# A change to a kernel

A Trainium2 kernel in Tile for eight cores. Each change is traced through the code before it is run; then its result is given, and at the end why.

## The inputs

From the reference program:

~~~python
D_MODEL = 2048
BATCH = 1
SEQ = 256
DEPTH = 2
N_MIXERS = 2
N_CONV_LAYERS = (DEPTH + 1) // 2
N_RWKV_LAYERS = DEPTH // 2
CONV_WIDTH = 3
HEAD_SIZE = 64
N_HEADS = D_MODEL // HEAD_SIZE
D_DECAY_LORA = 96
D_AAA_LORA = 96
D_GATE_LORA = 256
D_FF = 5632
RMS_EPS = 1e-6
GN_EPS = 64e-5
L2_EPS = 1e-12
kernel_name = "hybrid_shortconv_rwkv7_convffn"
_first_inputs = setup_float32
_narrow_inputs = setup_float32
~~~

The reference program's inputs, by name, type and shape, before any split over the cores:

~~~text
x: bfloat16 [1, 256, 2048]
norm_g: bfloat16 [2, 4, 2048]
sc_w_in: bfloat16 [1, 2048, 6144]
sc_conv: bfloat16 [1, 3, 2048]
sc_w_out: bfloat16 [1, 2048, 2048]
rw_mu: bfloat16 [1, 6, 2048]
rw_wr: bfloat16 [1, 2048, 2048]
rw_wk: bfloat16 [1, 2048, 2048]
rw_wv: bfloat16 [1, 2048, 2048]
rw_wo: bfloat16 [1, 2048, 2048]
rw_w0: bfloat16 [1, 2048]
rw_w1: bfloat16 [1, 2048, 96]
rw_w2: bfloat16 [1, 96, 2048]
rw_a0: bfloat16 [1, 2048]
rw_a1: bfloat16 [1, 2048, 96]
rw_a2: bfloat16 [1, 96, 2048]
rw_g1: bfloat16 [1, 2048, 256]
rw_g2: bfloat16 [1, 256, 2048]
rw_kk: bfloat16 [1, 2048]
rw_ka: bfloat16 [1, 2048]
rw_rk: bfloat16 [1, 32, 64]
rw_gn_g: bfloat16 [1, 2048]
rw_gn_b: bfloat16 [1, 2048]
ffn_w_up: bfloat16 [2, 2048, 11264]
ffn_conv: bfloat16 [2, 3, 11264]
ffn_conv_b: bfloat16 [2, 11264]
ffn_w_down: bfloat16 [2, 5632, 2048]
~~~

## The kernel

This version passes the check below. Parts that the changes do not touch are left out, as marked.

~~~python
from concourse import mybir
import concourse.bass as bass
ALU = mybir.AluOpType
AF = mybir.ActivationFunctionType
BF = mybir.dt.bfloat16
F32 = mybir.dt.float32
I32 = mybir.dt.int32
AXX = mybir.AxisListType.X
G = [list(range(8))]
AX = ("core_a", "core_b", "hbm")
D = 2048
KD = 16
FL = 704
DEC = -0.6065306597126334
def input_shard_spec():
    v = (None, AX)
    col = (None, None, AX)
    row = (None, AX, None)
    return {
        "sc_conv": col, "sc_w_out": row,
        "rw_wr": col, "rw_wk": col, "rw_wv": col, "rw_wo": row,
        "rw_w0": v, "rw_w2": col, "rw_a0": v, "rw_a2": col, "rw_g2": col,
        "rw_kk": v, "rw_ka": v, "rw_rk": row, "rw_gn_g": v, "rw_gn_b": v,
        "ffn_w_down": row,
    }
class Plan:
    def __init__(self):
        self.clk, self.ready, self.used, self.last = {}, {}, {}, {}
        self.dma, self.xch = 4.4, 0.0
        self.bulk = [False, False]
        self.cols = {}
    @staticmethod
    def key(ap):
        return getattr(getattr(ap, "tensor", None), "name", None)
    def start(self, op):
        t = self.clk.get(op.eng, 0.0)
        for k in op.reads:
            e, te = self.ready.get(k, (None, 0.0))
            t = max(t, te + (0.06 if e != op.eng else 0.0))
        return max(t, self.used.get(op.out, 0.0))
    def commit(self, op):
# ... lines 42 to 54 left out
    def __init__(self, plan, eng, fn, a, k, out, reads, cost, lat):
        self.plan, self.eng, self.fn, self.a, self.k = plan, eng, fn, a, k
        self.out, self.reads, self.cost, self.lat = out, reads, cost, lat
    def emit(self):
        self.fn(*self.a, **self.k)
        self.plan.commit(self)
def is_ap(x):
    return hasattr(x, "tensor") and hasattr(x, "ap")
def free_size(ap):
    n = 1
    for d in list(ap.shape)[1:]:
        n *= d
    return n
class Eng:
    def __init__(self, plan, eng, name, lazy):
        self._p, self._e, self._n, self._lazy = plan, eng, name, lazy
    def __getattr__(self, f):
# ... lines 72 to 74 left out
        def call(*a, **k):
            out = k["out"] if "out" in k else a[0]
            reads = [x for x in [*a, *k.values()] if is_ap(x) and x is not out]
            n = free_size(out)
            if f == "tensor_reduce":
# ... lines 80 to 86 left out
            elif self._n == "DVE":
                fast = 1.0
                if all(x.dtype == BF and self._p.key(x)[:3] not in ("mm_", "ax_") for x in [out, *reads]):
                    fast = {"tensor_tensor": 2.0, "tensor_copy": 4.0, "tensor_scalar": 4.0, "memset": 4.0}.get(f, 1.0)
                c, l = 0.07 + n / 960.0 / fast, 0.08
            else:
                c, l = 0.1 + n / 500.0, 0.1
            op = Op(self._p, self._n, fn, a, k, self._p.key(out), [self._p.key(x) for x in reads], c, l)
# ... lines 95 to 98 left out
def kernel(tc, ins, outs):
    nc = tc.nc
    plan = Plan()
    engs = ((nc.vector, "DVE"), (nc.scalar, "ACT"), (nc.gpsimd, "POOL"), (nc.tensor, "PE"))
    V, S, P, T = (Eng(plan, e, n, False) for e, n in engs)
    v, s_, p_, t_ = (Eng(plan, e, n, True) for e, n in engs)
    out = outs[0]
    pid = nc.sync.partition_id()
    from contextlib import ExitStack
    ET = mybir.EngineType
    with ExitStack() as es:
        const = es.enter_context(tc.sbuf_pool(name="const", bufs=1))
        wts = es.enter_context(tc.sbuf_pool(name="wts", bufs=1))
        acts = es.enter_context(tc.sbuf_pool(name="acts", bufs=1))
        ex = es.enter_context(tc.sbuf_pool(name="ex", bufs=2))
        wk = es.enter_context(tc.sbuf_pool(name="wk", bufs=2))
        sm = es.enter_context(tc.sbuf_pool(name="sm", bufs=2))
        dr = es.enter_context(tc.tile_pool(name="dr", bufs=1, space=bass.MemoryType.DRAM))
        pps = es.enter_context(tc.psum_pool(name="pps", bufs=2))
        rings = {}
        def ring(pool, name, dt, n):
            t = pool.tile([128, 512 if dt == F32 else 1024], dt, name=name)
            q = rings.setdefault(name, [])
            k = plan.key(t[:])
            if len(q) >= n:
                plan.used[k] = plan.last.get(q[-n], 0.0) + 0.06
            q.append(k)
            return t
        def bank(h, dt=F32):
            return ring(pps, f"mm_{h}", dt, 2)
        def abank(dt=F32, h=0):
            return ring(pps, f"ax_{h}", dt, 2)
        ident = const.tile([128, 128], BF, name="ident")
        V.memset(ident[:], 1.0)
        P.affine_select(out=ident[:], in_=ident[:], pattern=[[-1, 128]], compare_op=ALU.is_equal, fill=0.0,
                        base=0, channel_multiplier=1)
        slots = {}
        def wtile(shape, dt, tag, name):
            t = wts.tile(shape, dt, tag=tag, name=name)
            k = plan.key(t[:])
            if tag in slots:
                plan.used[k] = plan.last.get(slots[tag], 0.0)
            slots[tag] = k
            return t
        early = wtile([128, 6, D], BF, "wD", "early")
        xtok = []
        for h in range(2):
# ... lines 146 to 148 left out
        vrs = ex.tile([128, 6, 128], BF, tag="mix3", bufs=2, name="vrs")
# ... lines 150 to 156 left out
        def wdma(dst, src, paced=True):
            i = nc.sync.dma_start(out=dst, in_=src)
            n = 2 * free_size(dst) * 128 / 330e3
            k = plan.key(dst)
            plan.dma = max(plan.dma, plan.used.get(k, 0.0)) + n
            plan.ready[k] = ("DMA", plan.dma + 2.0)
            if paced and len(chain) >= 3:
                tc.add_manual_dep(i.ins, chain[-3].name,
                                  mybir.DependencyInfo(mybir.DependencyClass.Sync, mybir.DependencyReason.DATA),
                                  reason="pace")
            chain.append(i.ins)
        def kp(ap):
            return ap.rearrange("(k p) c -> p k c", p=128)
        xpad = dr.tile([8, D], BF, name="xpad")
        zrow = ex.tile([1, D], BF, tag="big", bufs=5, name="zrow")
# ... lines 172 to 175 left out
        P.dma_start(out=xpad[1:8, :], in_=ins["x"][0, 15:127:16, :])
        for n, nm in enumerate(("rw_w0", "rw_a0", "rw_kk", "rw_ka", "rw_gn_g", "rw_gn_b")):
            P.dma_start(out=vr3[6 + 2 * n:8 + 2 * n, :], in_=ins[nm].rearrange("a (m c) -> (a m) c", c=128))
        P.dma_start(out=vr3[18:20, :], in_=ins["rw_rk"][0].rearrange("(m q) c -> m (q c)", q=2))
        vr2 = vrs[:96, 1, :]
        for g, (j0, n) in enumerate(((1, 1), (4, 2), (2, 1), (0, 1), (3, 1))):
            r0 = (0, 1, 3, 4, 5)[g] * 16
            P.dma_start(out=vr2[r0:r0 + 16 * n, :], in_=ins["rw_mu"][0, j0:j0 + n].rearrange("j (k c) -> (j k) c", c=128))
# ... lines 184 to 191 left out
        for h in range(2):
            x17 = ex.tile([32, D], BF, tag="big", bufs=5, name="x17")
            x17s.append(x17)
            if h == 0:
                nc.sync.dma_start(out=x17[0:1, :], in_=xpad[bass.ds(pid, 1), :])
                nc.sync.dma_start(out=x17[1:17, :], in_=ins["x"][0, bass.ds(pid * 16, 16), :])
            else:
                nc.sync.dma_start(out=x17[0:17, :], in_=ins["x"][0, bass.ds(pid * 16 + 127, 17), :])
        fc = ins["ffn_conv"].rearrange("l t c -> (l t) c")
# ... lines 201 to 210 left out
        def load_up(l):
            w = wtile([128, KD, 2 * FL + 64], BF, "wup", "wup")
            for gu in range(2):
                for q in range(8):
                    o = (FL + 64) * gu
                    wdma(w[:, 2 * q:2 * q + 2, o:o + FL],
                         kp(ins["ffn_w_up"][l, 256 * q:256 * q + 256, bass.ds(pid * FL + 5632 * gu, FL)]))
                    if l == 0 and small:
                        small.pop(0)()
            return w
        def mid_up(w):
            V.tensor_copy(w[:, :, FL:FL + 64], w[:, :, 2 * FL:2 * FL + 64])
            return w
        def load_down(l, name):
            w = wtile([128, 6, D], BF, "wD", name)
            for q in range(5):
                wdma(w[:, q, :], ins["ffn_w_down"][l, 128 * q:128 * q + 128, :])
            V.memset(w[64:128, 5, :], 0.0)
            wdma(w[:64, 5, :], ins["ffn_w_down"][l, 640:704, :])
            return w
        ones_m = const.tile([128, 128], BF, name="ones_m")
        V.memset(ones_m[:], 1.0 / D)
        identf = const.tile([128, 128], F32, name="identf")
        V.tensor_copy(identf[:], ident[:])
        def blkmask(name, b):
            m = const.tile([128, 128], BF, name=name)
            P.memset(m[:], 1.0)
            n = 128 // b
            v = m[:].rearrange("p (n b) -> p n b", b=b)
            P.affine_select(out=v, in_=v, pattern=[[-b, n], [0, b]], compare_op=ALU.is_ge, fill=0.0,
                            base=0, channel_multiplier=1)
            P.affine_select(out=v, in_=v, pattern=[[b, n], [0, b]], compare_op=ALU.is_ge, fill=0.0,
                            base=b - 1, channel_multiplier=-1)
            return m
# ... lines 245 to 247 left out
        nup = const.tile([128, 128], BF, name="nup")
# ... lines 249 to 251 left out
        nlo = const.tile([128, 128], BF, name="nlo")
# ... lines 253 to 255 left out
        iup = const.tile([128, 128], BF, name="iup")
# ... lines 257 to 259 left out
        m_dT = const.tile([128, 128], BF, name="m_dT")
        P.tensor_tensor(out=m_dT[:], in0=nup[:], in1=b8[:], op=ALU.mult)
        m_d = const.tile([128, 128], BF, name="m_d")
        P.tensor_tensor(out=m_d[:], in0=nlo[:], in1=b8[:], op=ALU.mult)
        m_l3 = const.tile([128, 128], BF, name="m_l3")
        P.tensor_tensor(out=m_l3[:], in0=nlo[:], in1=b32[:], op=ALU.mult)
        m_l2 = const.tile([128, 128], BF, name="m_l2")
        P.tensor_tensor(out=m_l2[:], in0=m_l3[:], in1=m_d[:], op=ALU.subtract)
        P.tensor_tensor(out=m_l3[:], in0=nlo[:], in1=m_l3[:], op=ALU.subtract)
        hind = const.tile([128, 2], BF, name="hind")
        V.tensor_copy(hind[:], b64[:, 0:128:64])
        def bc4(m):
            return m[:].unsqueeze(1).to_broadcast([128, 4, 128])
        def vec_T(rows, n, name):
            ps = abank(BF)
            T.transpose(ps[:, :n], rows[:n, :], ident[:n, :n])
            t = const.tile([128, n], F32, name=name)
            V.tensor_copy(t[:], ps[:, :n])
            return t
        RS = 0.375
        def rsqrt_g(src, pp, n, eps, op=ALU.add, pre=None):
            x = sm.tile([128, n], F32, name="nx")
            if pre is not None:
                yield v.tensor_scalar(out=x[:pp], in0=src, scalar1=pre, scalar2=eps, op0=ALU.mult, op1=op)
            else:
                yield v.tensor_scalar(out=x[:pp], in0=src, scalar1=eps, scalar2=None, op0=op)
            t = sm.tile([128, n], I32, name="nt")
            yield v.tensor_scalar(out=t[:pp], in0=x[:pp].bitcast(I32), scalar1=1, scalar2=None, op0=ALU.logical_shift_right)
            y = sm.tile([128, n], F32, name="ny")
            yield v.tensor_scalar(out=y[:pp].bitcast(I32), in0=t[:pp], scalar1=-1.0, scalar2=float(0x5f3759df),
                            op0=ALU.mult, op1=ALU.add)
            a = sm.tile([128, n], F32, name="na")
# ... lines 292 to 294 left out
            c = sm.tile([128, n], F32, name="nb")
            yield v.scalar_tensor_tensor(out=c[:pp], in0=b[:pp], scalar=-10.0 / 3, in1=b[:pp], op0=ALU.add, op1=ALU.mult)
            y2 = sm.tile([128, n], F32, name="ny2")
            yield v.scalar_tensor_tensor(out=y2[:pp], in0=c[:pp], scalar=5.0, in1=y[:pp], op0=ALU.add, op1=ALU.mult)
            return y2
        def now(g):
            try:
                while True:
                    next(g).emit()
            except StopIteration as e:
                return e.value
        def rsqrt(*a, **k):
            return now(rsqrt_g(*a, **k))
        ng = vec_T(vr1, 128, "ng")
        V.tensor_scalar(out=ng[:], in0=ng[:], scalar1=RS, scalar2=None, op0=ALU.mult)
        def gvec(l, j):
            return ng[:, (l * 4 + j) * 16:(l * 4 + j) * 16 + 16]
        xT0 = []
        for h in range(2):
            junk = early[:, 4 + h, :]
            ss = sm.tile([128, 1], F32, name="ss0")
            S.activation(out=junk, in_=xtok[h], func=AF.Square, accum_out=ss[:])
            r = rsqrt(ss[:], 128, 1, 1e-6, pre=1.0 / D)
            xn = junk
            V.tensor_scalar(out=xn, in0=xtok[h], scalar1=r[:], scalar2=None, op0=ALU.mult)
            xt = early[:, h, :].rearrange("p (k t) -> p k t", t=128)
            for q in range(2):
                ps = abank(BF)
                pv = ps[:].rearrange("p (k t) -> p k t", t=128)
                for k in range(8):
                    T.transpose(pv[:, k, :], xn[:, (8 * q + k) * 128:(8 * q + k + 1) * 128], ident[:])
                V.tensor_tensor(out=xt[:, 8 * q:8 * q + 8, :], in0=pv,
                                in1=gvec(0, 0)[:, 8 * q:8 * q + 8].unsqueeze(2).to_broadcast([128, 8, 128]),
                                op=ALU.mult)
            xT0.append(xt)
        cv = const.tile([128, 32], F32, name="cv")
        cvh = const.tile([128, 8], F32, name="cvh")
        ka1 = const.tile([128, 2], F32, name="ka1")
        def make_cv():
            ps = abank(BF)
            T.transpose(ps[:, :32], vr3[:], ident[:32, :32])
            V.tensor_copy(cv[:], ps[:, :32])
            V.tensor_scalar(out=cv[:, 14:16], in0=cv[:, 14:16], scalar1=RS, scalar2=None, op0=ALU.mult)
            V.tensor_scalar(out=cvh[:], in0=cv[:, 6:14], scalar1=0.5, scalar2=None, op0=ALU.mult)
            V.tensor_scalar(out=ka1[:], in0=cvh[:, 6:8], scalar1=-1.0, scalar2=1.0, op0=ALU.mult, op1=ALU.add)
        def make_fv():
            fv = vec_T(vr4, 96, "fv")
            V.tensor_scalar(out=fv[:, 48:96], in0=fv[:, 48:96], scalar1=0.5, scalar2=None, op0=ALU.mult)
            for c0, cn in ((30, 6), (46, 2)):
                V.tensor_scalar(out=fv[64:128, c0:c0 + cn], in0=fv[64:128, c0:c0 + cn], scalar1=0.5, scalar2=None, op0=ALU.mult)
            W["fv"] = fv
        def fcol(l, gu, tap, i):
            c = 48 * gu + ((l * 3 + tap) * 5 + i if i < 5 else 30 + l * 3 + tap)
            return W["fv"][:, c:c + 1]
        def fbias(l, gu, i):
            c = 48 * gu + (36 + l * 5 + i if i < 5 else 46 + l)
            return W["fv"][:, c:c + 1]
        Wup0 = load_up(0)
        xres = []
        def make_xres():
            for h in range(2):
                x17 = x17s[h]
                ps = abank(BF)
                pv = ps[:, :288].rearrange("p (k t) -> p k t", t=18)
                for k in range(KD):
                    T.transpose(pv[:, k, 0:17], x17[:17, 128 * k:128 * k + 128], ident[:17, :17])
                xr = acts.tile([128, KD, 17], F32, name=f"xres{h}")
                V.tensor_copy(xr[:], pv[:, :, 0:17])
                xres.append(xr)
        side = [[], [], [], []]
        added, done = [0] * 4, [0] * 4
        def later(h, g):
            side[h].append(g)
            added[h] += 1
        def after(h, g):
            later(2 + h, g)
        def sider(h):
            while True:
                yield lambda: bool(side[h])
                yield from side[h].pop(0)
                done[h] += 1
        def settled(h, left=0):
            return lambda: added[h] - done[h] <= left
        def coll(h, sends):
            with tc.collective(replica_groups=G, shared_outs=[d[:] for d, _, _, _ in sends], sems=len(sends),
                               stream=f"s{h}") as cc:
                for (d, s, kind, pat), sem in zip(sends, cc.sems):
                    inc = cc.remote_dma_broadcast_einops(d[:], s[:], remote_sem=sem, **{kind: pat})
                    cc.wait_inc(sem, inc, acquire=[d[:]])
                    t = max(plan.ready.get(plan.key(s[:]), (0, 0.0))[1], plan.xch) + 0.5
                    plan.xch = t + free_size(d[:]) * 2 * 128 * 8 / 8 / 350e3
                    if plan.dma > t:
                        plan.xch += 1.8
                        plan.dma += 1.5
                    plan.ready[plan.key(d[:])] = ("X", plan.xch + 0.6)
        def make_mu():
            ps = abank(BF)
            T.transpose(ps[:, :96], vr2[:], ident[:96, :96])
            mu = const.tile([128, 2, 48], BF, name="mu")
            V.tensor_copy(mu[:].rearrange("p a b -> p (a b)"), ps[:, :96])
            W["mu"] = mu
        def out_proj(h, lhs, rhs, nk, halo, hook=None, lat=4.0):
            n, w = (129, 17) if halo else (128, 16)
            src = ex.tile([128, 8, KD, w], BF, name="a2s")
            def evac(mp, pv):
                a = pv.ap
                win = bass.AP(pv.tensor, pv.offset, [a[0], a[1], (16, 8), (1, w)])
                dst = src[:, :, 2 * mp:2 * mp + 2, :].rearrange("p s m t -> p m s t")
                if mp % 2:
                    yield s_.copy(dst, win)
                else:
                    yield v.tensor_copy(dst, win)
            for mp in range(8):
                yield settled(h, 1)
                ps = bank(h)
                pv = ps[:, :2 * n].rearrange("p (m t) -> p m t", t=n)
                for j in range(2):
                    m = 2 * mp + j
                    for k in range(nk):
                        yield t_.matmul(pv[:, j, :], lhsT=lhs(k, m), rhs=rhs(k), start=(k == 0), stop=(k == nk - 1))
                later(h, evac(mp, pv))
            yield settled(h)
            plan.bulk[h] = False
            rcv = ex.tile([128, 8, KD * w], BF, tag="big", bufs=5, name="a2r")
            coll(h, [(rcv, src[:].rearrange("p s m t -> p s (m t)"), "rearrange", "R p S f -> S p R f")])
            if hook:
                hook()
            ps = abank(h=h)
            for r in range(8):
                yield t_.matmul(ps[:, :KD * w], lhsT=ident[:], rhs=rcv[:, r, :], start=(r == 0), stop=(r == 7))
            return ps[:, :KD * w].rearrange("p (k t) -> p k t", t=w), w
        def stat(hp, w):
            sq = wk.tile([128, KD, 17], BF, name="sq", bufs=1)
            yield s_.activation(out=sq[:, :, :w], in_=hp, func=AF.Square)
            st = abank(h=h)
            for k in range(KD):
                yield t_.matmul(st[:, :w], lhsT=ones_m[:], rhs=sq[:, k, :w], start=(k == 0), stop=(k == KD - 1))
            return (yield from rsqrt_g(st[:, :w], 128, w, 1e-6))
        def kb(g, w):
            return g.unsqueeze(2).to_broadcast([128, KD, w])
        def tb(g, w):
            return g.unsqueeze(1).to_broadcast([128, KD, w])
        def post(h, hp, w, g1, g2):
            xr = xres[h][:, :, 17 - w:17]
            hg = wk.tile([128, KD, 17], F32, tag="f1k", bufs=4, name="hg")[:, :, :w]
            yield v.tensor_tensor(out=hg, in0=hp, in1=kb(g1, w), op=ALU.mult)
            r1 = yield from stat(hp, w)
            yield v.tensor_tensor(out=hg, in0=hg, in1=tb(r1[:, :w], w), op=ALU.mult)
            yield v.tensor_tensor(out=xr, in0=xr, in1=hg, op=ALU.add)
            if g2 is None:
                return None
            xg = wk.tile([128, KD, 17], F32, tag="f1k", bufs=4, name="xg")[:, :, :w]
            yield v.tensor_tensor(out=xg, in0=xr, in1=kb(g2, w), op=ALU.mult)
            r2 = yield from stat(xr, w)
            ln = ex.tile([128, KD, 17], BF, name="ln")[:, :, :w]
            yield v.tensor_tensor(out=ln, in0=xg, in1=tb(r2[:, :w], w), op=ALU.mult)
            return ln
        def gather(h, ln, w):
            s = ex.tile([128, KD, 16], BF, name="ags")
            yield v.tensor_copy(s[:], ln[:, :, w - 16:w])
            d = ex.tile([128, 8, KD, 16], BF, tag="big", bufs=5, name="agd")
            coll(h, [(d[:].rearrange("p r k t -> p r (k t)"), s[:].rearrange("p k t -> p (k t)"), "repeat", "R p f -> S p R f")])
            return d
        ch = acts.tile([128, 2, 258], BF, tag="hp0", name="ch")
        V.memset(ch[:, :, 0:2], 0.0)
        gb = acts.tile([128, 2, 258], BF, tag="hp1", name="gb")
        V.memset(gb[:, :, 0:1], 0.0)
        def mixer0(h):
            t0 = 128 * h
            hold = {}
            def evac(j, pv):
                if j == 1:
                    cs = hold["c"] = wk.tile([128, 2, 128], F32, tag="f1k", bufs=4, name="cs")
                    yield s_.copy(cs[:], pv)
                    return
                if j == 2:
# ... lines 471 to 474 left out
                    for m in range(2):
                        t1 = hold[m] = wk.tile([128, 128], F32, tag="u", bufs=6, name="ct")
# ... lines 477 to 485 left out
            for j in (1, 2, 0):
                yield settled(h, 1)
                ps = bank(h)
                pv = ps[:, :256].rearrange("p (m t) -> p m t", t=128)
                for m in range(2):
                    c = 256 * j + 128 * m
                    for k in range(KD):
                        yield t_.matmul(pv[:, m, :], lhsT=Win[:, k, c:c + 128], rhs=xT0[h][:, k, :],
                                        start=(k == 0), stop=(k == KD - 1))
                later(h, evac(j, pv))
            yield settled(h)
            return (yield from out_proj(h, lambda k, m: Wout[:, k, 128 * m:128 * m + 128], lambda k: gb[:, k, t0:t0 + 129], 2, True,
                                        (lambda: (make_cv(), make_fv(), make_mu(), make_xres())) if h == 0 else load_l0))
        def ffn(l, h, Wup, mid, Wd, xT, zc, act, halo, after_up=None):
            t0 = 128 * h
            ao = 1 if halo else 2
            def evac(i, pv, ng_):
                z = wk.tile([128, 2, 130], BF, name="z", bufs=3)
                zz = z[:, :ng_]
                yield s_.copy(zz[:, :, 2:130], pv[:, :ng_])
                yield p_.tensor_copy(zz[:, :, 0:2], zc[:, i, :ng_])
                yield p_.tensor_copy(zc[:, i, :ng_], zz[:, :, 128:130])
                u = []
                for gu in range(ng_):
                    t1 = wk.tile([128, 128], F32, tag="u", bufs=6, name=f"u{gu}")
                    yield s_.activation(out=t1[:], in_=pv[:, gu, :], func=AF.Identity, bias=fbias(l, gu, i), scale=fcol(l, gu, 2, i))
                    u.append(t1)
                after(h, arith(i, z, u, ng_))
            def arith(i, z, u, ng_):
# ... lines 515 to 520 left out
                if i == 5:
                    p = 64
                    u1 = wk.tile([128, 128], F32, tag="u", bufs=6, name="u1")
                    yield s_.copy(u1[:64], u[0][64:128])
                    u.append(u1)
                th = wk.tile([128, 128], F32, tag="u", bufs=6, name="th")
                yield s_.activation(out=th[:p], in_=u[0][:p], func=AF.Tanh, scale=0.5)
                yield v.scalar_tensor_tensor(out=th[:p], in0=th[:p], scalar=1.0, in1=u[0][:p], op0=ALU.add, op1=ALU.mult)
                yield v.tensor_tensor(out=act[:p, i, ao + t0:ao + 128 + t0], in0=th[:p], in1=u[1][:p], op=ALU.mult)
            plan.bulk[h] = True
            for i in range(6):
# ... lines 532 to 534 left out
                yield settled(2 + h, 1)
                ps = bank(h)
                pv = ps[:, :256].rearrange("p (m t) -> p m t", t=128)
                ng_ = 2 if i < 5 else 1
                for gu in range(ng_):
                    c = (FL + 64) * gu + 128 * i
                    for k in range(KD):
                        yield t_.matmul(pv[:, gu, :], lhsT=Wup[:, k, c:c + 128], rhs=xT[:, :, k, :],
                                        start=(k == 0), stop=(k == KD - 1))
                later(h, evac(i, pv, ng_))
# ... lines 545 to 549 left out
            def lhs(k, m):
                return Wd[:, k, 128 * m:128 * m + 128]
            def rhs(k):
                return act[:, k, t0:t0 + 129] if halo else act[:, k, t0 + 2:t0 + 130]
            return (yield from out_proj(h, lhs, rhs, 6, halo))
        def zbuf():
            zc = acts.tile([128, 6, 2, 2], BF, name="zc")
            V.memset(zc[:], 0.0)
            a = acts.tile([128, 6, 260], BF, name="act")
            V.memset(a[:, :, 0:1], 0.0)
            V.memset(a[64:128, 5, :], 0.0)
            return zc, a
        def mixes(h, ln):
            xx = ex.tile([128, 256], BF, tag="mix", bufs=2, name="xx")
            x3 = xx[:].rearrange("p (k t) -> p k t", t=16)
            yield v.tensor_tensor(out=x3, in0=ln[:, :, 0:16], in1=ln[:, :, 1:17], op=ALU.subtract)
            def mix(g, name):
                o = ex.tile([128, 3 * KD, 16], BF, tag="mix3", bufs=2, name=name)
                o4 = o[:].rearrange("p (a k) t -> p a k t", a=3)
                yield v.tensor_tensor(out=o4, in0=x3.unsqueeze(1).to_broadcast([128, 3, KD, 16]),
                                      in1=W["mu"][:, g].rearrange("p (a k) -> p a k", a=3).unsqueeze(3).to_broadcast([128, 3, KD, 16]), op=ALU.mult)
                yield v.tensor_tensor(out=o4, in0=o4, in1=ln[:, :, 1:17].unsqueeze(1).to_broadcast([128, 3, KD, 16]), op=ALU.add)
                return [o[:, 16 * a:16 * a + 16] for a in range(3)]
            mw, ma, mg = yield from mix(0, "mwag")
            ps = abank(h=h)
            for j, (src, c, n) in enumerate(((mw, 0, 96), (ma, 96, 96), (mg, 192, 128), (mg, 320, 128))):
                for k in range(KD):
                    yield t_.matmul(ps[:n, 16 * j:16 * j + 16], lhsT=W["W1"][:, k, c:c + n], rhs=src[:, k, :], start=(k == 0), stop=(k == KD - 1))
            hs = ex.tile([128, 4, 16], BF, name="hs")
            pv = ps[:, :64].rearrange("p (j t) -> p j t", t=16)
            yield v.memset(hs[96:128, 0:2, :], 0.0)
            yield s_.activation(out=hs[:96, 0, :], in_=pv[:96, 0, :], func=AF.Tanh)
            yield s_.copy(hs[:96, 1, :], pv[:96, 1, :])
            gt = wk.tile([128, 2, 16], F32, name="gt")
            yield s_.activation(out=gt[:], in_=pv[:, 2:4, :], func=AF.Tanh, scale=0.5)
            yield v.tensor_scalar(out=hs[:, 2:4, :], in0=gt[:], scalar1=0.5, scalar2=0.5, op0=ALU.mult, op1=ALU.add)
            mk, mr, mv = yield from mix(1, "mkrv")
            res = []
            sends = []
            for s, nm in ((hs[:], "hd"), (mk, "kd"), (mr, "rd"), (mv, "vd")):
                f = 64 if nm == "hd" else 256
                d = ex.tile([128, 8, f // 16, 16], BF, tag=("hd" if nm == "hd" else "big"), bufs=(2 if nm == "hd" else 5), name=nm)
                sends.append((d[:].rearrange("p r k t -> p r (k t)"), s.rearrange("p k t -> p (k t)"), "repeat", "R p f -> S p R f"))
# ... lines 593 to 597 left out
        def make_hpad():
            for h in range(2):
                hpad.append([])
                for n, nm in enumerate(("atp", "rtp")):
                    t = acts.tile([128, 2, 2, 128], BF, tag=f"hp{2 * h + n}", name=f"{nm}{h}")
                    for e in range(2):
                        P.memset(t[64 - 64 * e:128 - 64 * e, e], 0.0)
                    hpad[h].append(t)
        def rwkv(h, hd, kd, rd, vd):
            def proj(w, d, ms=(0, 1), pv=None):
                if pv is None:
                    pv = bank(h)[:, :256].rearrange("p (m t) -> p m t", t=128)
                for m in ms:
                    for k in range(KD):
                        yield t_.matmul(pv[:, m, :], lhsT=w[:, k, 128 * m:128 * m + 128], rhs=d[:, :, k, :], start=(k == 0), stop=(k == KD - 1))
                return pv
            def lora2(parts):
                ps = bank(h)
                pv = ps[:, :256].rearrange("p (m t) -> p m t", t=128)
                for m in range(2):
                    for n, (w, p, j) in enumerate(parts):
                        yield t_.matmul(pv[:, m, :], lhsT=w[:p, 128 * m:128 * m + 128], rhs=hd[:p, :, j, :], start=(n == 0), stop=(n == len(parts) - 1))
                return pv
            def t2(name, dt=BF, n=128):
                if dt == F32:
                    return wk.tile([128, 2, n], dt, tag="f1k", bufs=4, name=name)
                return wk.tile([128, 2, n], dt, name=name, bufs=(2 if name in ("bt", "kt", "gs", "bv", "vT") else 1))
            wps = yield from lora2([(W2w, 96, 0)])
            tw = t2("tw", F32)
            for m in range(2):
                yield s_.activation(out=tw[:, m, :], in_=wps[:, m, :], func=AF.Tanh, bias=cvh[:, 0 + m:1 + m], scale=0.5)
            ld = t2("ld", F32)
            yield v.tensor_scalar(out=ld[:], in0=tw[:], scalar1=0.5 * DEC, scalar2=0.5 * DEC, op0=ALU.mult, op1=ALU.add)
# ... lines 631 to 634 left out
            ncm = sm.tile([128, 2], F32, name="ncm")
            yield v.tensor_scalar(out=ncm[:].unsqueeze(2), in0=cl[:, :, 64:65], scalar1=-1.0, scalar2=None, op0=ALU.mult)
            ep, en = t2(f"ep{h}", BF, 129), t2("en", BF, 129)
            for m in range(2):
                yield s_.activation(out=ep[:, m, :], in_=cl[:, m, :], func=AF.Exp, bias=ncm[:, m:m + 1])
                yield s_.activation(out=en[:, m, :], in_=cl[:, m, :], func=AF.Exp, bias=cl[:, m, 64:65], scale=-1.0)
            aps = yield from lora2([(W2a, 96, 1)])
            ta = t2("ta", F32)
            for m in range(2):
                yield s_.activation(out=ta[:, m, :], in_=aps[:, m, :], func=AF.Tanh, bias=cvh[:, 2 + m:3 + m], scale=0.5)
            av = t2("av")
            yield v.tensor_scalar(out=av[:], in0=ta[:], scalar1=0.5, scalar2=0.5, op0=ALU.mult, op1=ALU.add)
# ... lines 647 to 650 left out
            gs = t2("gs")
            later(h, iter([s_.copy(gs[:], gps)]))
            yield settled(h)
            kps = yield from proj(W["krv"][:, 0], kd)
            ku, sq = t2("ku"), t2("ksq")
            for m in range(2):
                yield s_.activation(out=sq[:, m, :], in_=kps[:, m, :], func=AF.Square, scale=cv[:, 10 + m:11 + m])
                yield v.tensor_scalar(out=ku[:, m, :], in0=kps[:, m, :], scalar1=cv[:, 10 + m:11 + m], scalar2=None, op0=ALU.mult)
            k2 = t2("k2")
            yield v.tensor_tensor(out=k2[:], in0=kps, in1=kf[:], op=ALU.mult)
            rps = yield from proj(W["krv"][:, 1], rd, (0,))
            sps = abank(h=h)
            for m in range(2):
                yield t_.matmul(sps[:, 2 * m:2 * m + 2], lhsT=sq[:, m, :], rhs=hind[:], start=True, stop=True)
            yield from proj(W["krv"][:, 1], rd, (1,), rps)
            vps = yield from proj(W["krv"][:, 2], vd)
            vT = t2("vT")
            yield s_.copy(vT[:], vps)
            rn = yield from rsqrt_g(sps[:, 0:4], 128, 4, 1e-24, op=ALU.max)
            rb = wk.tile([128, 4, 64], F32, tag="f1k", bufs=4, name="rb")
            yield v.tensor_scalar(out=rb[:], in0=rn[:, :4].unsqueeze(2).to_broadcast([128, 4, 64]), scalar1=RS, scalar2=None, op0=ALU.mult)
            nps = abank(h=h)
            npv = nps[:, :256].rearrange("p (m t) -> p m t", t=128)
            for m in range(2):
                yield t_.matmul(npv[:, m, :], lhsT=rb[:, 2 * m:2 * m + 2, :].rearrange("p a b -> p (a b)"), rhs=identf[:], start=True, stop=True)
            kn = t2("kn")
            yield v.tensor_tensor(out=kn[:], in0=ku[:], in1=npv, op=ALU.mult)
            bt, kt = t2("bt"), t2("kt")
            atp, rtp = hpad[h]
            for e in range(2):
                b = 64 * e
                yield v.tensor_tensor(out=atp[b:b + 64, e], in0=kn[b:b + 64], in1=ep[b:b + 64, :, 0:128], op=ALU.mult)
            ba = t2("ba")
            yield v.tensor_tensor(out=ba[:], in0=kn[:], in1=av[:], op=ALU.mult)
            yield v.tensor_tensor(out=bt[:], in0=ba[:], in1=en[:, :, 1:129], op=ALU.mult)
            yield v.tensor_tensor(out=kt[:], in0=k2[:], in1=en[:, :, 1:129], op=ALU.mult)
            for e in range(2):
                b = 64 * e
                yield v.tensor_tensor(out=rtp[b:b + 64, e], in0=rps[b:b + 64], in1=ep[b:b + 64, :, 1:129], op=ALU.mult)
            rk = t2("rk")
            for m in range(2):
                yield v.scalar_tensor_tensor(out=rk[:, m, :], in0=rps[:, m, :], scalar=cv[:, 18 + m:19 + m], in1=k2[:, m, :], op0=ALU.mult, op1=ALU.mult)
            def heads(lhs, pad, aside=False):
                ps = bank(h) if aside else abank(h=h)
                pv = ps[:].rearrange("p (q t) -> p q t", t=128)
                for m in range(2):
                    yield t_.matmul(pv[:, 2 * m:2 * m + 2, :], lhsT=lhs[:, m, :], rhs=pad[:, :, m, :], start=True, stop=True)
                return pv
            def heads_t(pad, rhs):
                ps = abank(h=h)
                pv = ps[:].rearrange("p (q t) -> p q t", t=128)
                for q in range(4):
                    yield t_.matmul(pv[:, q, :], lhsT=pad[:, q % 2, q // 2, :], rhs=rhs[:, q // 2, :], start=True, stop=True)
                return pv
            SL = {"Dm": 0, "DT": 1, "L2": 2, "L3": 3, "MakT": 4, "MrbT": 5, "MrkT": 6, "i1": 7, "D2": 8, "D2T": 9,
                  "D4": 0, "Q1T": 1, "T8T": 8, "NT": 7, "N": 9, "Tn": 0, "V1": 1, "I20": 2, "TT0": 8, "I21": 3, "TT1": 2}
            def t4(name):
                return rkt[SL[name]]
            def late_mask(lhs, pad, m, name):
                pv = yield from heads(lhs, pad, True)
                t = t4(name)
                yield s_.copy(t[:], pv)
                yield p_.tensor_tensor(out=t[:], in0=t[:], in1=bc4(m), op=ALU.mult)
            if h == 1:
                yield lambda: "yA" in ev_
            p2 = yield from heads_t(atp, bt)
            Dm = t4("Dm")
            yield v.tensor_tensor(out=Dm[:], in0=p2, in1=bc4(m_d), op=ALU.mult)
            L3 = t4("L3")
            yield s_.copy(L3[:], p2)
            pT = yield from heads(bt, atp)
            DT = t4("DT")
            yield v.tensor_tensor(out=DT[:], in0=pT, in1=bc4(m_dT), op=ALU.mult)
            i1 = t4("i1")
            yield v.tensor_tensor(out=i1[:], in0=DT[:], in1=bc4(ident), op=ALU.add)
            L2 = t4("L2")
            yield p_.tensor_tensor(out=L2[:], in0=L3[:], in1=bc4(m_l2), op=ALU.mult)
            yield p_.tensor_tensor(out=L3[:], in0=L3[:], in1=bc4(m_l3), op=ALU.mult)
            def mm4(*terms):
                ps = abank(h=h)
                pv = ps[:].rearrange("p (q t) -> p q t", t=128)
                for q in range(4):
                    for n, (a, b) in enumerate(terms):
                        yield t_.matmul(pv[:, q, :], lhsT=(ident[:] if a is None else a[:, q, :]), rhs=(ident[:] if b is None else b[:, q, :]),
                                        start=(n == 0), stop=(n == len(terms) - 1))
                return pv
            def ev(name, *terms):
                pv = yield from mm4(*terms)
                t = t4(name)
                yield v.tensor_copy(t[:, 0:2], pv[:, 0:2])
                yield s_.copy(t[:, 2:4], pv[:, 2:4])
                return t
            D2 = yield from ev("D2", (DT, Dm))
            D2T = yield from ev("D2T", (Dm, DT))
            MakT = t4("MakT")
            later(h, late_mask(kt, atp, nup, "MakT"))
            D4 = yield from ev("D4", (D2T, D2))
            Q1T = yield from ev("Q1T", (D2, i1), (None, i1))
            MrbT = t4("MrbT")
            later(h, late_mask(bt, rtp, iup, "MrbT"))
            TT = yield from ev("T8T", (D4, Q1T), (None, Q1T))
            MrkT = t4("MrkT")
            later(h, late_mask(kt, rtp, iup, "MrkT"))
            vt = wk.tile([128, 4, 64], BF, name="vt", bufs=1)
            bv = t2("bv")
            def vtok():
                pst = bank(h, BF)
                for m in range(2):
                    yield t_.transpose(pst[:, 128 * m:128 * m + 128], vT[:, m, :], ident[:])
                yield s_.copy(vt[:].rearrange("p q c -> p (q c)"), pst[:, :256])
            def bonus():
                bps = bank(h)
                bpv = bps[:, :256].rearrange("p (m t) -> p m t", t=128)
                for m in range(2):
                    yield t_.matmul(bpv[:, m, :], lhsT=b64[:], rhs=rk[:, m, :], start=True, stop=True)
                yield v.tensor_tensor(out=bv[:], in0=bpv, in1=vT[:], op=ALU.mult)
                for m in range(2):
                    yield v.tensor_scalar(out=bv[:, m, :], in0=bv[:, m, :], scalar1=cv[:, 16 + m:17 + m], scalar2=None, op0=ALU.add)
            later(h, vtok())
            later(h, bonus())
            for lev, Lo in ((0, L2), (1, L3)):
                NT = yield from ev("NT", (Lo, TT))
                N = yield from ev("N", (TT, Lo))
                Tn = yield from ev("Tn", (TT, None))
                V1 = yield from ev("V1", (NT, Tn), (None, Tn))
                I2 = yield from ev(f"I2{lev}", (N, NT), (None, None))
                TT = yield from ev(f"TT{lev}", (V1, I2))
            yield settled(h)
            def mmv(terms):
                ps = abank(h=h)
                pv = ps[:, :256].rearrange("p (q c) -> p q c", c=64)
                for q in range(4):
                    ts = [f(q) for f in terms]
                    for n, (l_, r_) in enumerate(ts):
                        yield t_.matmul(pv[:, q, :], lhsT=l_, rhs=r_, start=(n == 0), stop=(n == len(ts) - 1))
                return pv
            def st_term(lhs, s):
                def f(q):
                    return lhs[:, q % 2, q // 2, :], s[:, q // 2, :]
                return f
            zt = [lambda q: (MakT[:, q, :], vt[:, q, :])]
            if h == 1:
                yield "S"
                sps2, epA = st8["S"]
                ecm = sm.tile([128, 2], F32, name="ecm")
                yield s_.activation(out=ecm[:].unsqueeze(2), in_=cl[:, :, 64:65], func=AF.Exp)
                yield v.tensor_tensor(out=ecm[:].unsqueeze(2), in0=ecm[:].unsqueeze(2), in1=epA[:, :, 128:129], op=ALU.mult)
                sp, sn = wk.tile([128, 2, 64], BF, name="sp"), wk.tile([128, 2, 64], BF, name="sn")
# ... lines 799 to 802 left out
            Z = wk.tile([128, 4, 64], BF, name="Z", bufs=1)
            yield v.tensor_copy(Z[:], zp)
            up = yield from mmv([lambda q: (TT[:, q, :], Z[:, q, :])])
            U = wk.tile([128, 4, 64], BF, name="U", bufs=1)
# ... lines 807 to 812 left out
            if h == 0:
                pst = bank(h, BF)
                for m in range(2):
                    yield t_.transpose(pst[:, 128 * m:128 * m + 128], bt[:, m, :], ident[:])
                    yield t_.transpose(pst[:, 256 + 128 * m:384 + 128 * m], kt[:, m, :], ident[:])
                bk = wk.tile([128, 2, 2, 128], BF, name="bk", bufs=1)
                yield s_.copy(bk[:].rearrange("p a m c -> p (a m c)"), pst[:, :512])
                sp_ = bank(h)
                spv = sp_[:, :256].rearrange("p (m e c) -> p m e c", m=2, e=2)
                for m in range(2):
                    yield t_.matmul(spv[:, m], lhsT=bk[:, 0, m, :], rhs=U[:, 2 * m:2 * m + 2, :], start=True, stop=False)
                    yield t_.matmul(spv[:, m], lhsT=bk[:, 1, m, :], rhs=vt[:, 2 * m:2 * m + 2, :], start=False, stop=True)
                ssb = wk.tile([128, 2, 64], F32, name="ssb", bufs=1)
                for e in range(2):
# ... lines 827 to 829 left out
            s1 = sm.tile([128, 4], F32, name="s1")
            yield v.tensor_reduce(out=s1[:], in_=yp, axis=AXX, op=ALU.add)
            yield v.tensor_scalar(out=s1[:], in0=s1[:], scalar1=1.0 / 64, scalar2=None, op0=ALU.mult)
            yc = wk.tile([128, 4, 64], F32, tag="f1k", bufs=4, name="yc")
            yield v.tensor_tensor(out=yc[:], in0=yp, in1=s1[:].unsqueeze(2).to_broadcast([128, 4, 64]), op=ALU.subtract)
            ysq = wk.tile([128, 4, 64], F32, tag="f1k", bufs=4, name="ysq")
            yield s_.activation(out=ysq[:], in_=yc[:], func=AF.Square)
            s2 = sm.tile([128, 4], F32, name="s2")
            yield v.tensor_reduce(out=s2[:], in_=ysq[:], axis=AXX, op=ALU.add)
            yr = yield from rsqrt_g(s2[:], 128, 4, 64e-5, pre=1.0 / 64)
            yn = wk.tile([128, 4, 64], BF, name="yn", bufs=1)
            yield v.tensor_tensor(out=yn[:], in0=yc[:], in1=yr[:, :4].unsqueeze(2).to_broadcast([128, 4, 64]), op=ALU.mult)
            pst = abank(BF, h)
            for m in range(2):
                yield t_.transpose(pst[:, 128 * m:128 * m + 128], yn[:, 2 * m:2 * m + 2, :].rearrange("p a c -> p (a c)"), ident[:])
            gy = t2("gy")
            yo = t2("yo", F32)
            for m in range(2):
                yield v.scalar_tensor_tensor(out=yo[:, m, :], in0=pst[:, 128 * m:128 * m + 128], scalar=cv[:, 14 + m:15 + m], in1=bv[:, m, :],
                                       op0=ALU.mult, op1=ALU.add)
            yield v.tensor_tensor(out=gy[:], in0=yo[:], in1=gs[:], op=ALU.mult)
            return (yield from out_proj(h, lambda k, m: W["Wo"][:, k, 128 * m:128 * m + 128], lambda k: gy[:, k, :], 2, False))
        ev_ = set()
        W = {}
        def load_l0():
# ... lines 855 to 863 left out
            wkrv = wtile([128, 3, KD, 256], BF, "wA", "wkrv")
            for j, nm in enumerate(("rw_wk", "rw_wr", "rw_wv")):
                for q in range(2):
                    wdma(wkrv[:, j, 8 * q:8 * q + 8, :], kp(ins[nm][0, 1024 * q:1024 * q + 1024, :]))
# ... lines 868 to 872 left out
        def get_mid(l, w):
            if ("mid", l) not in W:
                W["mid", l] = mid_up(w)
            return W["mid", l]
        def load_wo():
            wo = wtile([128, 2, D], BF, "wo", "wo")
            for q in range(2):
                wdma(wo[:, q, :], ins["rw_wo"][0, 128 * q:128 * q + 128, :])
            W["Wo"] = wo
        def load_l1():
            W["up1"] = load_up(1)
        def load_d1():
            W["Wd1"] = load_down(1, "wD")
            W["z1"] = zbuf()
            ev_.add("wo")
        W2w = wts.tile([96, 256], BF, name="w2w")
        W2a = wts.tile([96, 256], BF, name="w2a")
        W2g = wts.tile([128, 2, 256], BF, name="w2g")
        onesf = const.tile([128, 1], F32, name="onesf")
        V.memset(onesf[:], 1.0)
        rkt = [acts.tile([128, 4, 128], BF, name=f"rkt{i}") for i in range(10)]
        def half(h):
            hp, w = yield from mixer0(h)
            ln = yield from post(h, hp, w, gvec(0, 1), gvec(0, 2))
            ev_.add(("mx", h))
            xT = yield from gather(h, ln, 17)
# ... lines 899 to 903 left out
            z0, a0 = W["z0"]
            hp, w = yield from ffn(0, h, Wup0, lambda: get_mid(0, Wup0), W["Wd0"], xT, z0, a0, True, load_l1 if h == 1 else None)
            if h == 1:
                load_d1()
            ev_.add("ffn0" + "AB"[h])
            ln = yield from post(h, hp, w, gvec(0, 3), gvec(1, 0))
            m = yield from mixes(h, ln)
            hp, w = yield from rwkv(h, *m)
            ln = yield from post(h, hp, w, gvec(1, 1), gvec(1, 2))
            xT = yield from gather(h, ln, 16)
            yield "wo"
# ... lines 915 to 918 left out
            z1, a1 = W["z1"]
            hp, w = yield from ffn(1, h, W["up1"], lambda: get_mid(1, W["up1"]), W["Wd1"], xT, z1, a1, False)
            ev_.add("ffn1" + "AB"[h])
            yield from post(h, hp, w, gvec(1, 3), None)
            if h == 1:
                yield "outA"
            if h == 0:
                W["ot"] = ex.tile([128, 1024], BF, tag="a2s", name="ot")
                W["od"] = wtile([128, 8, 1024], BF, "wA", "od")
            od, ot = W["od"], W["ot"]
            s = ex.tile([128, KD, 16], BF, name="ags")
# ... lines 930 to 945 left out
            def step(x):
                try:
                    x[1] = next(x[0])
                except StopIteration:
                    x[1] = None
# ... lines 951 to 980 left out
~~~

## The check

Each version is built for the chip and then run in the instruction-level simulator with its race detector on. The run must end, and the outputs must be finite and agree with the reference within bounds. A version can fail by a data race, a semaphore race, a deadlock, NaN or inf, wrong values, a read of memory that it has not written, or a refusal by the build. The simulator fills memory that was never written with NaN and refuses most reads of bytes that still belong to an earlier tile. Tile gives a tile its slot at its first write; tiles of one tag take their slots in the order in which the code first writes them, while other ready work may be reordered; a deadlock over slots is found when the kernel is built. The race detector takes semaphore waits and drains, with what follows from them, as order. Queue order serves between TensorE's matmuls and transposes, except in the row-tile case below; on another engine it does not order a compute instruction's write after an earlier compute instruction's read, whatever the distance. It also counts as data races, when nothing orders them, two engines on one PSUM bank and 32-partition quadrant, reads included; two matmuls from different row tiles of one tiling mode into one bank and quadrant; and two Pool instructions in which different Q7 cores both read or both write the same 16 partitions, the cores being counted from each operand's start partition. A wait on an engine's compute instruction covers its earlier compute instructions. Most reads of SBUF or PSUM bytes last written under another tensor's name are refused, padding included.

## Change 1, to the kernel above

~~~diff
--- before.py
+++ after.py
@@ -114,10 +114,10 @@
         wk = es.enter_context(tc.sbuf_pool(name="wk", bufs=2))
         sm = es.enter_context(tc.sbuf_pool(name="sm", bufs=2))
         dr = es.enter_context(tc.tile_pool(name="dr", bufs=1, space=bass.MemoryType.DRAM))
-        pps = es.enter_context(tc.psum_pool(name="pps", bufs=2))
+        pps = es.enter_context(tc.psum_pool(name="pps", bufs=1))
         rings = {}
-        def ring(pool, name, dt, n):
-            t = pool.tile([128, 512 if dt == F32 else 1024], dt, name=name)
+        def ring(name, dt, n):
+            t = pps.tile([128, 512 if dt == F32 else 1024], dt, tag=name, bufs=n, name=name)
             q = rings.setdefault(name, [])
             k = plan.key(t[:])
             if len(q) >= n:
@@ -125,9 +125,11 @@
             q.append(k)
             return t
         def bank(h, dt=F32):
-            return ring(pps, f"mm_{h}", dt, 2)
+            return ring(f"mm_{h}", dt, 2)
         def abank(dt=F32, h=0):
-            return ring(pps, f"ax_{h}", dt, 2)
+            return ring(f"ax_{h}", dt, 1)
+        def tbank(dt=F32):
+            return ring("tx", dt, 2)
         ident = const.tile([128, 128], BF, name="ident")
         V.memset(ident[:], 1.0)
         P.affine_select(out=ident[:], in_=ident[:], pattern=[[-1, 128]], compare_op=ALU.is_equal, fill=0.0,
@@ -319,7 +321,7 @@
             V.tensor_scalar(out=xn, in0=xtok[h], scalar1=r[:], scalar2=None, op0=ALU.mult)
             xt = early[:, h, :].rearrange("p (k t) -> p k t", t=128)
             for q in range(2):
-                ps = abank(BF)
+                ps = bank(q, BF)
                 pv = ps[:].rearrange("p (k t) -> p k t", t=128)
                 for k in range(8):
                     T.transpose(pv[:, k, :], xn[:, (8 * q + k) * 128:(8 * q + k + 1) * 128], ident[:])
@@ -691,13 +693,13 @@
             for m in range(2):
                 yield v.scalar_tensor_tensor(out=rk[:, m, :], in0=rps[:, m, :], scalar=cv[:, 18 + m:19 + m], in1=k2[:, m, :], op0=ALU.mult, op1=ALU.mult)
             def heads(lhs, pad, aside=False):
-                ps = bank(h) if aside else abank(h=h)
+                ps = abank(h=h) if aside else tbank()
                 pv = ps[:].rearrange("p (q t) -> p q t", t=128)
                 for m in range(2):
                     yield t_.matmul(pv[:, 2 * m:2 * m + 2, :], lhsT=lhs[:, m, :], rhs=pad[:, :, m, :], start=True, stop=True)
                 return pv
             def heads_t(pad, rhs):
-                ps = abank(h=h)
+                ps = tbank()
                 pv = ps[:].rearrange("p (q t) -> p q t", t=128)
                 for q in range(4):
                     yield t_.matmul(pv[:, q, :], lhsT=pad[:, q % 2, q // 2, :], rhs=rhs[:, q // 2, :], start=True, stop=True)
@@ -726,19 +728,22 @@
             L2 = t4("L2")
             yield p_.tensor_tensor(out=L2[:], in0=L3[:], in1=bc4(m_l2), op=ALU.mult)
             yield p_.tensor_tensor(out=L3[:], in0=L3[:], in1=bc4(m_l3), op=ALU.mult)
-            def mm4(*terms):
-                ps = abank(h=h)
-                pv = ps[:].rearrange("p (q t) -> p q t", t=128)
-                for q in range(4):
-                    for n, (a, b) in enumerate(terms):
-                        yield t_.matmul(pv[:, q, :], lhsT=(ident[:] if a is None else a[:, q, :]), rhs=(ident[:] if b is None else b[:, q, :]),
-                                        start=(n == 0), stop=(n == len(terms) - 1))
-                return pv
+            turn = [0]
             def ev(name, *terms):
-                pv = yield from mm4(*terms)
                 t = t4(name)
-                yield v.tensor_copy(t[:, 0:2], pv[:, 0:2])
-                yield s_.copy(t[:, 2:4], pv[:, 2:4])
+                turn[0] += 1
+                for g in range(2):
+                    ps = bank(h) if turn[0] % 2 else tbank()
+                    pv = ps[:, :256].rearrange("p (q t) -> p q t", t=128)
+                    for q in range(2):
+                        for n, (a, b) in enumerate(terms):
+                            yield t_.matmul(pv[:, q, :], lhsT=(ident[:] if a is None else a[:, 2 * g + q, :]),
+                                            rhs=(ident[:] if b is None else b[:, 2 * g + q, :]),
+                                            start=(n == 0), stop=(n == len(terms) - 1))
+                    if g:
+                        yield s_.copy(t[:, 2:4], pv)
+                    else:
+                        yield v.tensor_copy(t[:, 0:2], pv)
                 return t
             D2 = yield from ev("D2", (DT, Dm))
             D2T = yield from ev("D2T", (Dm, DT))
@@ -754,12 +759,12 @@
             vt = wk.tile([128, 4, 64], BF, name="vt", bufs=1)
             bv = t2("bv")
             def vtok():
-                pst = bank(h, BF)
+                pst = abank(BF, h)
                 for m in range(2):
                     yield t_.transpose(pst[:, 128 * m:128 * m + 128], vT[:, m, :], ident[:])
                 yield s_.copy(vt[:].rearrange("p q c -> p (q c)"), pst[:, :256])
             def bonus():
-                bps = bank(h)
+                bps = abank(h=h)
                 bpv = bps[:, :256].rearrange("p (m t) -> p m t", t=128)
                 for m in range(2):
                     yield t_.matmul(bpv[:, m, :], lhsT=b64[:], rhs=rk[:, m, :], start=True, stop=True)
~~~

### Trace

1. Hunks in order.
 - Pool and `ring`: `pps` becomes `bufs=1`, and every tile is made as `pps.tile([128, 512 or 1024], dt, tag=name, bufs=n)`.
 - `bank` keeps 2 slots for `mm_0` and `mm_1`. `abank` drops to 1 slot for `ax_0` and `ax_1`. The new `tbank` has tag `tx` with 2 slots, shared by both halves.
 - The setup transposes of x move from `ax_0` to `bank(q, BF)`.
 - `heads` with `aside` goes from `mm_h` to `ax_h`; `heads` without it, and `heads_t`, go from `ax_h` to `tx`.
 - `mm4` is removed; `ev` does two half-size products per call, on `mm_h` at odd turns and `tx` at even ones.
 - `vtok` and `bonus` move from `mm_h` to `ax_h`.

2. Space. A tile is 512×4 or 1024×2 = 2048 bytes per partition, one bank. Before: four tags × 2 = 8 banks. After: 2+2+1+1+2 = 8 banks. PSUM has exactly 8 of 2 KiB per partition, so it fits with none spare. A per-tag `bufs` larger than the pool's is the form already used by `tag="big", bufs=5` in a pool of 2. In `ring`, `len(q) >= n` with n = 1 reads `q[-1]`, the previous tile; this is only the time estimate. The name `tx` misses the `("mm_", "ax_")` test, which also alters only a cost.

3. Main question: with one slot, is a second `ax_h` tile ever first written while a read of the first one still comes later in code order? That could be a slot cycle. Setup: `vec_T` for `ng` transposes into `ax_0` and copies out at once by `V.tensor_copy(t[:], ps[:, :n])`. The hook of half 0 runs `make_cv`, `make_fv`, `make_mu` and `make_xres`, each transposing and then copying before the next `abank`. `make_xres` does it twice, h = 0 then h = 1, the copy between them. The hook runs before `ps = abank(h=h)` in `out_proj`, so half 0 holds no `ax_0` tile then. These default to h = 0 and do not touch `ax_1`.

4. `out_proj` returns `hp`, a view of `ax_h`, to `post`. Does `stat`'s `st = abank(h=h)` collide? Order in `post`: `hg = hp*g1` reads `hp`; then `stat` yields `s_.activation(out=sq..., in_=hp)`, the last read; then the 16 matmuls write `st`. Both readers precede that write. `rsqrt_g` reads `st` in its first operation (`out=x[:pp], in0=src`) and the printed rest works on x, t, y. The second `stat` reads `xr`, which is SBUF, and its `st` follows the first one's reader. With `g2 is None` it returns earlier. Between `ffn` and `post`, half 1 calls `load_d1()`, which holds DMAs and memsets and takes no bank.

5. `mixes`: `ps = abank(h=h)` gets its groups, then three activation or copy reads; nothing else in it takes a bank. In `rwkv`, `sps` (`ax_h`) is written after the `rps` projection's first part and read at `rsqrt_g(sps[:, 0:4]...)`. Between them lie only `proj` calls on `bank(h)` and `vT`. Then `nps` is written from `rb`, which depends on `rn`, and is read by `kn`. One live tile each time.

6. Side jobs now share `ax_h` with the main line. Could `late_mask`, `vtok` or `bonus` interleave with a main `ax_h` use? They are queued after `D2T`, well after `kn` has been emitted. From there to `yield settled(h)` after the level loop, the main line calls only `ev`, which takes `bank(h)` or `tbank()`. `sider` does `yield from side[h].pop(0)`, one job at a time, so the side jobs cannot overlap each other either: each one's reader (`s_.copy(t[:], pv)`, the copy to `vt`, the multiply into `bv`) comes before the next job's matmul. `mmv`, the next `ax_h` user, stands behind `settled(h)`. That closes the most dangerous overlap.

7. After that: `zp` is copied to Z before `up` is made. The lines making U and yp are partly left out (807 to 812), as is `half`; they are not guessed at. In half 0 the state block takes `bank(h)` only, while `yp` waits for `tensor_reduce` and the `yc` subtract. `pst = abank(BF, h)` follows both. It is read into `yo`, and `out_proj` takes `ax_h` much later.

8. `mm_h` under the new `ev`. On entry the last two `mm_h` tiles are `rps` and `vps`. Their readers are `rtp`, `rk` and `vT`, all emitted before `p2`. Turn 1 (D2): g = 0 and g = 1 take the slots of `rps` and `vps`. No side job holds `mm_h` any more, and `gs` was settled. Turn 3 (D4): g = 0 reuses D2's first tile, whose `v.tensor_copy` has been emitted; g = 1 reuses the second, copied by `s_`. Turn 17 (TT1) is odd and on `mm_h` again. The later `bank(h, BF)` finds both read.

9. `tx`: `p2` has readers Dm and the L3 copy; `pT` has DT. Turn 2 (D2T): g = 0 takes `p2`'s slot and g = 1 `pT`'s, all readers emitted earlier. Can half 1 enter while half 0 still uses `tx`? Half 1 stops at `yield lambda: "yA" in ev_` before `p2`. The line setting `yA` is left out; the ten `rkt` tiles are shared by both halves as well, so their values depend on the same gate. Even apart from it, an A tile's reader directly follows its own matmuls in one generator.

10. Values in the split `ev`. Does g = 0's evacuation destroy something that g = 1 reads? g = 0 writes `t[:, 0:2]`; g = 1 reads `a[:, 2*g+q]`, indices 2 and 3. Disjoint even under aliasing. The SL reuse also holds: D4 over Dm (slot 0) after D2T; Q1T over DT (1); T8T over D2 (8) after Q1T; I20 over L2 (2) after N; TT0 over T8T (8) after Tn; I21 over L3 (3); TT1 over I20 (2), whose last reader was TT0's product. `None` gives `ident`, as before. Output shapes: `pv` is [128, 2, 128] and so is `t[:, 0:2]`.

11. Accumulation: q = 0 finishes start to stop before q = 1 starts in that bank. The Trainium skill's PSUM page says a starting matmul clears written-bits over the bank, not data, so the completed q = 0 sum stays. Only two groups share a bank, never open together. Bytes read: 256 columns, all written. `heads` writes all 512 before reading; the x transposes write all 1024.

12. Bank conflict: ACT and DVE evacuations of one `ev` now lie in two different tiles, thus different banks. TensorE writing g = 1 while DVE reads g = 0 is also on another bank. The matmuls' operands all start at partition 0, so no row tiles differ. Operands are legal: fp32 PSUM read into bf16 SBUF by ACT and DVE; GpSimd's `late_mask` multiply reads `t`, SBUF.

13. `mm4` has no printed caller left; `ring`'s printed callers match the new signature. `load_l0` is partly left out. Its printed part issues weight DMAs; whether an unseen line takes a bank cannot be told.

14. Weighing: the riskiest access is the single `ax_h` slot shared by side jobs and main line; the main line's `ev` leaving `ax_h` and `yield settled(h)` before `mmv` close it. No fault follows from the printed lines, so the forecast is that the check is passed.

Verdict before the run: it passes the check (chance of passing: 88 in 100).

### Result

The version deadlocked.

~~~text
concourse.bass_interp.DeadlockException: Deadlock detected!
Tile ax_1_2726 (needed by I-2734, InstMatmult from kernel.py::59) is waiting for a slot of tag 'ax_1' (without tag= or offset=, a tile's tag is its name) of pool 'pps' (bufs=1); all of that tag's slots are held by ax_1_2708.
If the tiles on a line above must be live at the same time, raise bufs= for their tag or give some of them another tag.
Core 0, ins I-2735, InstMatmult from kernel.py::59 deadlocked waiting for instruction I-2734, InstMatmult from kernel.py::59 to start in instruction I-2735
Core 0, ins I-2736, InstMatmult from kernel.py::59 deadlocked waiting for instruction I-2735, InstMatmult from kernel.py::59 to start in instruction I-2736
Core 0, ins I-2744, InstMatmult from kernel.py::59 deadlocked waiting for instruction I-2743, InstMatmult from concourse/kernels/
~~~

## Trying a fix

The message says ax_1_2726, first written by I-2734, waits for the only `ax_1` slot, held by ax_1_2708. Step 4 took `st = abank(h=h)` for the caller's half, but `def stat(hp, w)` has no `h`: it closes over kernel's variable, left at 1 by the printed setup loops. So half 0's statistics use `ax_1` too, beside half 1's hidden output, `mixes` or statistics tile. Two slots tolerated that; `return ring(f"ax_{h}", dt, 1)` does not. One cycle: half 0's `st` matmuls wait for half 1's `hp`, whose Square reader waits for the one `sq` slot, freed only by those matmuls. Which use is 2708 is not shown; the cut chain is TensorE queue order. A repair can give `stat` its caller's half. A second `ax_1` slot would exceed eight banks. Other printed lazy `abank` calls have their own `h`.

~~~diff
--- before.py
+++ after.py
@@ -426,5 +426,5 @@
                 yield t_.matmul(ps[:, :KD * w], lhsT=ident[:], rhs=rcv[:, r, :], start=(r == 0), stop=(r == 7))
             return ps[:, :KD * w].rearrange("p (k t) -> p k t", t=w), w
-        def stat(hp, w):
+        def stat(h, hp, w):
             sq = wk.tile([128, KD, 17], BF, name="sq", bufs=1)
             yield s_.activation(out=sq[:, :, :w], in_=hp, func=AF.Square)
@@ -441,5 +441,5 @@
             hg = wk.tile([128, KD, 17], F32, tag="f1k", bufs=4, name="hg")[:, :, :w]
             yield v.tensor_tensor(out=hg, in0=hp, in1=kb(g1, w), op=ALU.mult)
-            r1 = yield from stat(hp, w)
+            r1 = yield from stat(h, hp, w)
             yield v.tensor_tensor(out=hg, in0=hg, in1=tb(r1[:, :w], w), op=ALU.mult)
             yield v.tensor_tensor(out=xr, in0=xr, in1=hg, op=ALU.add)
@@ -448,5 +448,5 @@
             xg = wk.tile([128, KD, 17], F32, tag="f1k", bufs=4, name="xg")[:, :, :w]
             yield v.tensor_tensor(out=xg, in0=xr, in1=kb(g2, w), op=ALU.mult)
-            r2 = yield from stat(xr, w)
+            r2 = yield from stat(h, xr, w)
             ln = ex.tile([128, KD, 17], BF, name="ln")[:, :, :w]
             yield v.tensor_tensor(out=ln, in0=xg, in1=tb(r2[:, :w], w), op=ALU.mult)
~~~

Each half's statistics now take its own `ax_h`, after both reads of `hp` and, the second time, after the first statistic was read. No half waits on the other's `ax` slot, and the total stays at eight banks. The one `sq` slot remains shared, as in the passing kernel. Remaining risks are a bank use in a left-out line, such as in `load_l0`, and a slot fault on the shared `tx` behind this one. A pass is more likely than not. Chance of passing: 83 in 100.

The patched version passed the check.

The run confirms that passing the caller's half to `stat` removes the deadlock with the same eight banks; the patched version was not run on a chip. The patch cures the fault, adds no order between the halves and gives up no part of the change. The run does not show that the `sq` cycle was the one that closed. That `h` is still 1 when `stat` runs also rests on left-out lines, though the message's `ax_1` fits.

## Why change 1 failed

The deciding rule comes from the check's own text: tiles of one tag are first written in code order, and a deadlock over slots is found when the kernel is built. A tile cannot take the only slot while the work that would free it waits behind that tile's first write. The free `h` stood in the passing kernel too; there the second slot of `ax_1` left room for a tile of the other half.

On a chip. The build stops while the instructions are being ordered, so no program exists and nothing reaches a chip.

The trace in hindsight. Step 4 went wrong. It asked whether `st = abank(h=h)` collides with `hp` and answered "Both readers precede that write", taking `h` as the half that calls `stat`. It never looked at the signature `def stat(hp, w)` or at the call `r1 = yield from stat(hp, w)`, which pass no half.

Steps 5 and 6 inherit the error. "One live tile each time" and the closure by `settled(h)` count only users within one half, while half 0's `stat` can fall between a write and a read of `ax_1` in half 1. Step 9 did ask whether the halves meet on `tx`; the same question was not asked of `ax_1`. Step 14 therefore named the right tag but closed it on an insufficient line. The bank total of step 2 and the turn count of step 8 hold, and the patched version passed with both unchanged.

To carry over. When a change lowers the number of slots of a tag, resolve every free variable in the calls that choose the tag, through the function's parameters and enclosing loops, and list users from all interleaved generators before closing the slot question.
